# A change to a kernel

A Trainium2 kernel in raw Bass. Each change is traced through the code before it is run; then its result is given, and at the end why.

## The inputs

From the reference program:

~~~python
D_MODEL = 1024
BATCH = 1
SEQ = 512
DEPTH = 2
N_A_LAYERS = DEPTH // 2
N_B_LAYERS = DEPTH - N_A_LAYERS
FOX_HEADS = 16
FOX_HEAD_DIM = D_MODEL // FOX_HEADS
FOX_WIDTH = FOX_HEADS * FOX_HEAD_DIM
FOX_IN_COLS = 3 * FOX_WIDTH + FOX_HEADS
MLA_HEADS = 8
QK_NOPE_DIM = 128
QK_ROPE_DIM = 64
V_HEAD_DIM = 128
Q_LORA_RANK = 384
KV_LORA_RANK = 256
ROPE_BASE = 10000.0
D_FF = 4 * D_MODEL
Q_BLOCK = 128
EPS = 1e-6
DEPTH_2 = 1
N_BRANCH = 4
MIX = D_MODEL // 4
ML_HEADS = 4
ML_DH = MIX // ML_HEADS
ML_CHUNK = 64
GLA_HEADS = 4
GLA_DH = MIX // GLA_HEADS
GLA_RANK = 16
GLA_TAU = 16.0
GLA_CHUNK = 16
CONF_WIDTH = 31
SC_WIDTH = 3
FFN_WIDTH = 3
FFN_HIDDEN = ((8 * D_MODEL // 3 + 255) // 256) * 256
IN_WIDTH = sum(w for _, w in IN_SPLITS)
_drawn_inputs = setup_inputs
def setup_inputs(seed=0):
    out = dict(first_inputs(seed))
    for name, value in second_inputs(seed + 1).items():
        if name != "x":
            out[name + "_2"] = value
    return out
def setup_inputs(seed=0):
    import zlib
    import numpy as np
    out = dict(_drawn_inputs(seed))
    spreads = {}
    factors = {'norm_mix_g': 3.139,
     'kv_norm_g': 8.0,
     'mla_kv_a_norm_g': 7.94,
     'mla_q_a_norm_g': 8.0,
     'tm_post_g_2': 3.706,
     'cm_pre_g_2': 2.943,
     'cm_post_g_2': 4.022,
     'ml_i_bias_2': 64.0,
     'ml_f_bias_2': 51.592,
     'ml_norm_g_2': 8.0,
     'gla_a_bias_2': 6.506,
     'gla_norm_g_2': 8.0,
     'conf_dw_b_2': 8.0,
     'conf_ln_g_2': 8.0,
     'conf_ln_b_2': 44.5,
     'conf_out_b_2': 30.17,
     'merge_gate_b_2': 8.0}
    for name, (base, spread) in spreads.items():
        noise = np.random.default_rng([zlib.crc32(name.encode()), seed]).standard_normal(out[name].shape)
        drawn = base * np.exp(spread * noise) if base else spread * noise
        out[name] = __import__('jax').numpy.asarray(drawn.astype(out[name].dtype))
    for name, factor in factors.items():
        out[name] = (out[name] * factor).astype(out[name].dtype)
    return out
~~~

## The kernel

This version passes the check below. Parts that the changes do not touch are left out, as marked.

~~~python
from contextlib import ExitStack
import numpy as np
import concourse.bass as bass
from concourse import mybir
F32 = mybir.dt.float32
F32R = mybir.dt.float32r
BF16 = mybir.dt.bfloat16
I32 = mybir.dt.int32
ACT = mybir.ActivationFunctionType
ALU = mybir.AluOpType
AX_X = mybir.AxisListType.X
P = 128
T = 512
D = 1024
KT = D // P
PANEL = KT * P
# ... lines 17 to 47 left out
BRANCHES = 4
# ... lines 49 to 60 left out
PANEL0, at = {}, 0
for _name, _n in RUNS:
    PANEL0[_name] = at
    at += _n
N_PANELS = at
W_O_AT, EARLY_AT = (0, 1, 2, 3, 6, 7, 10, 11), (4, 5, 8, 9)
# ... lines 67 to 83 left out
N_VEC = at
# ... lines 85 to 96 left out
        for part in range(3):
# ... lines 98 to 131 left out
    for part in (conf, sc, ml, gla):
# ... lines 133 to 144 left out
    first = np.cumsum((0,) + FFN2_CHUNKS)
# ... lines 146 to 203 left out
class Steps:
    def __init__(self, sem):
        self.sem, self.count, self.moved = sem, 0, 0
    def mark(self, ins):
        ins.then_inc(self.sem, 1)
        self.count += 1
        return self.moved + self.count
# ... lines 211 to 217 left out
def program(nc, d, out, crow):
    with ExitStack() as ctx:
        def sb(name, shape, dt=F32):
            return ctx.enter_context(nc.sbuf_tensor(name, shape, dt))
        def sem(name):
            return ctx.enter_context(nc.semaphore(name))
        x = sb("x", [P, KT, T])
        b_hi = [sb(f"b_hi{i}", [P, KT, T], F32R) for i in range(3)]
        with nc.sbuf_tensor("early", [P, KT, T], F32) as early:
            pass
        b_lo = [sb(f"b_lo{i}", [P, KT, T], F32R) for i in (2, 0, 1)]
        b_lo = [b_lo[1], b_lo[2], b_lo[0]]
        w_raw = [sb(f"w_raw{i}", [P, PANEL]) for i in range(2)]
        w_hi = [sb(f"w_hi{i}", [P, PANEL], F32R) for i in range(2)]
        w_lo = [sb(f"w_lo{i}", [P, PANEL], F32R) for i in range(2)]
        vec = sb("vec", [P, N_VEC])
# ... lines 234 to 241 left out
        bank = [ctx.enter_context(nc.psum_tensor(f"bank{i}", [P, T], F32)) for i in range(8)]
        acc = bank[0:2]
# ... lines 244 to 316 left out
        merged = [ar(5), ar(6)]
# ... lines 318 to 327 left out
        def gate_at(j, m, b):
            return early_gate[BRANCHES * j + b] if isinstance(j, int) and j < 2 else gate[m][b]
# ... lines 330 to 335 left out
        early_hi, early_lo = ([b[1][:, 2 * p:2 * p + 2, :].rearrange("p a t -> p (a t)") for p in range(EARLY_W)]
                              for b in (b_hi, b_lo))
        narrow_hi, narrow_lo = ([e[1][:, h * PANEL // 2:(h + 1) * PANEL // 2] for h in range(2)] for e in (early_hi, early_lo))
        up_bank = acc + s_bank[0:2]
        hid_a, hid_v = ar(8), ar(9)
        ml_s_std = ar(31)
        rmin, rsum, rinv = small[:, 0:8], small[:, 8:16], small[:, 16:24]
        P_AT = [P * i * (i + 1) // 2 for i in range(QB)]
# ... lines 344 to 353 stand in the diff
        prep_hi, prep_lo = sem("prep_hi"), sem("prep_lo")
        norm_sum, norm_rstd, root_ln = sem("norm_sum"), sem("norm_rstd"), sem("root_ln")
        f_mm, f_abs, f_ln, f_cum = (sem(n) for n in ("f_mm", "f_abs", "f_ln", "f_cum"))
        crow_out, ones_set = sem("crow_out"), sem("ones_set")
        crow_in = [sem("crow_in0"), sem("crow_in1")]
# ... lines 359 to 366 left out
        dve_step = sem("dve_step")
# ... lines 368 to 391 left out
        gate_early, gate_done, branch_read, merge_out, merge_hi, merge_lo = (
            sem(n) for n in ("gate_early", "gate_done", "branch_read", "merge_out", "merge_hi", "merge_lo"))
# ... lines 394 to 398 left out
        TILE0, before = {}, 0
# ... lines 400 to 402 left out
        FREE0 = dict(TILE0, w_o=TILE0["mix_in"], ffn2=TILE0["mix_in"] + KT)
# ... lines 404 to 413 left out
        HID0 = {"ff_a": 0, "ff_b": FF_CHUNKS * KT, "ffn2": 2 * FF_CHUNKS * KT}
        HID_AT = [sum(FFN2_CHUNKS[:c]) for c in range(len(FFN2_CHUNKS))]
        FFN2_STEPS, first = [], 0
# ... lines 417 to 419 left out
        wflat = d["wstream"]
        block = ctx.enter_context(nc.Block())
        def load_x(eng, i):
            w = KT * T // X_PARTS
            eng.dma_start(x[:].rearrange("p k t -> p (k t)")[:, i * w:(i + 1) * w], d["xT"][:, i * w:(i + 1) * w])\
# ... lines 425 to 438 stand in the diff
            def load_run(first, n):
                assert first % 2 == 0 and n % 2 == 0
                with sp.Fori(first // 2, (first + n) // 2) as half:
                    for s in range(2):
                        load(s, 2 * half + s, (2 * half + s) * (P * PANEL), PANEL)
            n_ada, ada0 = 6 * KT, PANEL0["ff_a"] + KT
            load_run(2, ada0 - 2)
            sp.wait_ge(s_ready, 3 * FOX_HEADS)
            with sp.Fori(0, n_ada // 2) as half:
                for s in range(2):
                    load(s, 2 * half + (ada0 + s), (2 * half + (ada0 + s)) * (P * PANEL), PANEL)
                    sp.wait_ge(ada_done, 2 * half + s)
                    sp.dma_start(ada_w[s], d["ada"][bass.ds((2 * half + s) * P, P), :]).then_inc(ada_in[s], 16)
            load_run(ada0 + n_ada, PANEL0["mla"] - ada0 - n_ada)
            base = PANEL0["mla"] * P * PANEL
            with sp.Fori(0, MLA_HEADS) as h:
                load(0, 2 * h + PANEL0["mla"], h * (P * (Q_COLS + KV_COLS)) + base, Q_COLS)
                load(1, 2 * h + (PANEL0["mla"] + 1), h * (P * (Q_COLS + KV_COLS)) + (base + P * Q_COLS), KV_COLS)
            base += MLA_HEADS * P * (Q_COLS + KV_COLS)
            with sp.Fori(0, (PANEL0["mix_in"] - PANEL0["mla_out"]) // 2) as half:
                for s in range(2):
                    load(s, 2 * half + (PANEL0["mla_out"] + s), (2 * half + s) * (P * PANEL) + base, PANEL)
# ... lines 461 to 473 left out
            with sp.Fori(0, KT) as k:
                sp.wait_ge(x_done, k + (2 * KT + 1))
                sp.dma_start(out[:, bass.ds(k * T, T)], x[:, bass.ds(k, 1), :].rearrange("p a t -> p (a t)"))\
                  .then_inc(out_done, 16)
            sp.wait_ge(out_done, 16 * KT)
        @block.gpsimd
        def _(pool):
# ... lines 481 to 498 left out
            pool.dma_start(rope, d["rope"]).then_inc(rope_in, 16)
            pool.dma_start(fold_t[:, 0:P], d["fold"]).then_inc(rope_in, 16)
            pool.wait_ge(hid_lo, HID0["ffn2"])
# ... lines 502 to 515 left out
        def _(pe):
            def products(dst, slot, n, rhs_hi, rhs_lo, at, step, width=P, before_k=None):
                for k in range(n):
                    if before_k is not None:
                        before_k(k)
                    c = at + k * step
                    whi, wlo = w_hi[slot][:, c:c + width], w_lo[slot][:, c:c + width]
                    nc.tensor.matmul(dst, whi, rhs_hi(k), start=(k == 0), stop=False)
                    nc.tensor.matmul(dst, whi, rhs_lo(k), start=False, stop=False)
                    last = nc.tensor.matmul(dst, wlo, rhs_hi(k), start=False, stop=(k == n - 1))
                return last
            def panel_ready(g):
                pe.wait_ge(w_lo_done, g + 1)
# ... lines 529 to 531 left out
            def tile(g, t, slot, buf, n=KT, before_k=None, free=None):
                panel_ready(g)
                bank_free(t if free is None else free)
                products(acc[slot][:], slot, n, lambda k: b_hi[buf][:, k, :],
                         lambda k: b_lo[buf][:, k, :], 0, P, before_k=before_k).then_inc(mm_done, 1)
            def begin(run, s, buf, k0, k1):
# ... lines 538 to 547 left out
                if k1 == KT:
                    last.then_inc(mm_done, 1)
# ... lines 550 to 561 left out
            def ready_k(base):
                return lambda k: pe.wait_ge(prep_lo, base + k + 1)
            def sum_squares(norm, prepared, squares=ssum):
                pe.wait_ge(prep_lo, prepared)
# ... lines 566 to 618 left out
            def fox_tile(g, slot, before_k=None):
                tile(g, g, slot, 0, before_k=before_k)
            def forget_gates():
                pe.wait_ge(const_in, 16 * N_CONST)
# ... lines 623 to 630 left out
            def pair_logits(a, m, part):
                if not (isinstance(a, int) and a == 0 and part == 0):
                    pe.wait_ge(row_min, 6 * a + (2 * part - 1))
# ... lines 634 to 645 left out
            def pair_context(a, vm, c_end):
                pe.wait_ge(t_free, c_end)
                for kb in range(QB):
                    w = T - P * kb
                    for h in range(2):
                        rows = slice(FOX_DH * h, FOX_DH * (h + 1))
# ... lines 652 to 659 left out
                    pe.wait_ge(p_ready, 2 * a + (h + 1))
                    turn_free(c + i)
                    turn_unit(pair_probs[m][h], u, (bank + i) % 2).then_inc(t_ready, 1)
            def fox_step(pp, m, attend=True, late=True, start=False):
# ... lines 664 to 672 stand in the diff
                    turn_pair(p - 2, m, ((0, 2), (1, 0)), c, o)
                if attend:
                    pe.wait_ge(acc_free, 3 * p - 1)
                    pair_logits(p - 1, o, 0)
                    turn_values(3 * p - 1, c + 2 if late else 0, o if late else 0)
                fox_tile(3 * p + 1, o)
# ... lines 679 to 686 left out
                fox_tile(3 * p + 2, m)
# ... lines 688 to 715 left out
            def ffn(run, buf, hid, norm):
                for i, (what, c) in enumerate(FF_ORDER):
                    if what == "u":
                        segment(run, i * KT, KT, buf,
                                lead=(lambda: sum_squares(norm, PREP0[norm] + KT)) if i == 0 else None,
                                before_k=ready_k(PREP0[norm]) if i == 0 else None)
                    else:
                        first = HID0[run] + c * KT
                        segment(run, i * KT, KT, hid[c % 2],
                                before_k=lambda k, first=first: pe.wait_ge(hid_lo, first + k + 1))
# ... lines 726 to 732 left out
            def rope_keys():
                pe.wait_ge(acc_free, t0 + QKT + KVKT + 1)
                pe.wait_ge(rope_in, 32)
                nc.tensor.matmul(s_bank[0][:], fold_t[:, 0:P], kr_raw, start=True, stop=True).then_inc(kr_mm, 1)
            def mla_step(h, m, project=True, attend=True, late=True):
# ... lines 738 to 742 left out
                if project:
                    panel_ready(g)
                    for i, at in enumerate((0, NOPE)):
                        bank_free(t + i)
                        products(acc[i][:], 0, QKT, lambda k: b_hi[2][:, k, :], lambda k: b_lo[2][:, k, :],
                                 at, NOPE + 2 * ROPE).then_inc(mm_done, 1)
# ... lines 749 to 756 left out
                if project:
                    panel_ready(g + 1)
                    for i, at in enumerate((0, NOPE)):
                        bank_free(t + 2 + i)
                        products(acc[i][:], 1, KVKT, lambda k: b_hi[2][:, QKT + k, :],
                                 lambda k: b_lo[2][:, QKT + k, :], at, NOPE + VDIM).then_inc(mm_done, 1)
# ... lines 763 to 776 left out
            pe.wait_ge(acc_free, TILE0["mla_out"] - 1)
# ... lines 778 to 792 left out
            for f in range(KT):
# ... lines 794 to 802 left out
                if f % (KT // 2) == KT // 2 - 1:
                    last.then_inc(mm_done, 1)
                last = nc.tensor.matmul(acc[0][:], early_hi[0][:, w], b_lo[0][:, f, :], start=False, stop=(f == KT - 1),
                                        skip_group_check=True)
            last.then_inc(mm_done, 1)
            pe.wait_ge(x_sum, KT + 2)
            sum_squares("final", PREP0["final"] + KT)
            def mix_tile(i, slot):
# ... lines 811 to 813 left out
                products(acc[slot][:], slot, KT, lambda k: b_hi[0][:, k, :], lambda k: b_lo[0][:, k, :], 0, P)\
                    .then_inc(mm_done, 1)
# ... lines 816 to 832 left out
            def feature_sum(src, ready, count, done):
                pe.wait_ge(ready, count)
# ... lines 835 to 1007 left out
            def branch_tiles(j, m):
                panel_ready(5 * j + (g0 + (BRANCHES if isinstance(j, int) and j == KT - 1 else 2 * BRANCHES)))
                for b in range(BRANCHES):
# ... lines 1011 to 1013 left out
                    else:
                        pe.wait_ge(branch_read, 4 * j + (b - 3))
                    products(branch_bank[b][:], m, 2, lambda k: b_hi[1][:, 2 * b + k, :], lambda k: b_lo[1][:, 2 * b + k, :],
                             2 * b * P, P).then_inc(mm_done, 1)
# ... lines 1018 to 1028 left out
            pe.wait_ge(branch_read, BRANCHES * (KT - 1) + 1)
            for j in range(KT):
                tile(PANEL0["w_o"] + W_O_AT[j], TILE0["w_o"] + j, j % 2, 2,
                     before_k=(lambda k: pe.wait_ge(merge_lo, k + 1)) if j == 0 else None, free=FREE0["w_o"] + j)
# ... lines 1033 to 1036 left out
            def first_hidden():
# ... lines 1038 to 1046 left out
                def third(p, f):
                    ins = nc.tensor.matmul(up_bank[p][:], early_hi[p][:, f * P:(f + 1) * P], b_lo[0][:, f, :], start=False,
                                           stop=(f == KT - 1), skip_group_check=True)
                    if f == KT - 1:
                        ins.then_inc(mm_done, 1)
# ... lines 1052 to 1063 left out
                for s in range(2):
                    panel_ready(g0 + EARLY_W + s)
                    pe.wait_ge(acc_free, f0 + s + 1)
                    products(acc[s][:], s, KT, lambda k: b_hi[0][:, k, :], lambda k: b_lo[0][:, k, :], 0, P).then_inc(mm_done, 1)
                with pe.Fori(EARLY_W // 2 + 1, FFN2_CHUNKS[0]) as half:
                    for s in range(2):
                        tile(2 * half + (g0 + s), 2 * half + (TILE0["ffn2"] + s), s, 0, free=2 * half + (f0 + s))
            for what, c, first in FFN2_STEPS:
# ... lines 1072 to 1076 left out
                else:
                    segment("ffn2", first, KT, 1 + c % 2, depth=n,
                            before_k=lambda k, at=at: pe.wait_ge(hid_lo, at + k + 1))
            sum_squares("ffn_y", PREP0["ffn_y"] + KT)
        @block.scalar
        def _(act):
            def split(half, slot, width, used, to=None):
                act.wait_ge(w_in[slot], 16 * half + 16)
                if used is not None:
                    act.wait_ge(mm_done, used)
                to = w_hi[slot][:, 0:width] if to is None else to
                nc.scalar.activation(to, w_raw[slot][:, 0:width], ACT.Copy).then_inc(w_hi_done, 1)
# ... lines 1089 to 1114 left out
            def prepare(np, src, tile_free, k, s, gain, dst, width=D):
                if tile_free is not None:
                    act.wait_ge(acc_free, tile_free)
                if not (isinstance(np, int) and np < 2):
                    act.wait_ge(prep_lo, np - 1)
                for buf, at, g in zip(dst[0], dst[1], gain):
                    g_col = vec[:, bass.ds(k + VEC[g], 1)]
                    act.activation(b_hi[buf][:, bass.ds(k + at, 1), :].rearrange("p a t -> p (a t)"), src, ACT.Copy,
# ... lines 1123 to 1129 left out
            def inverse_root(dst, mean, bias, done):
                act.wait_ge(root_ln, roots.mark(act.activation(dst, mean, ACT.Ln, bias=bias)))
                act.activation(dst, dst, ACT.Exp, scale=-0.5).then_inc(done, 1)
            def root(norm, dst=rstd, bias=eps):
                act.wait_ge(norm_sum, NORM[norm] + 1)
                inverse_root(dst, c_bank[:], bias, norm_rstd)
            def ready_root():
                act.preload_act_table_set("natural_log_exp_and_others")
# ... lines 1138 to 1150 stand in the diff
                if k >= 2:
                    act.wait_ge(start_sum, k - 1)
                act.activation(sq[k % 2], x[:, k, :], ACT.Square).then_inc(start_sq, 1)
                if k == 3:
                    split(0, 1, PANEL, None)
# ... lines 1156 to 1167 left out
            def read_probs(n, m, c, par):
                if not (isinstance(n, int) and n < 2):
                    act.wait_ge(pv_done, n - 1)
                for u, (at, w) in enumerate(((0, T), (T, T), (2 * T, T // 2))):
                    act.wait_ge(t_ready, c + (u + 1))
                    act.activation(probs_t[m][:, at:at + w], t_bank[(par + u) % 2][:, 0:w], ACT.Copy).then_inc(t_free, 1)
            def read_values(m, c, par):
                act.wait_ge(t_ready, c + 1)
                act.activation(v_tok[m], t_bank[par][:], ACT.Copy).then_inc(t_free, 1)
# ... lines 1177 to 1180 left out
            def pair_exponentials(a, m, part):
                for h in range(2):
                    act.wait_ge(row_min, 6 * a + (2 * part + h + 1))
# ... lines 1184 to 1188 left out
            def read_pair(a, units, c, bank):
                for i, (h, u) in enumerate(units):
# ... lines 1191 to 1194 left out
                    act.activation(probs_t[h][:, at:at + w], t_bank[(bank + i) % 2][:, 0:w], ACT.Copy).then_inc(t_free, 1)
# ... lines 1196 to 1245 left out
            def ffn(run, hid, before, norm, last_mid):
                for i, (what, c) in enumerate(FF_ORDER):
                    t0 = TILE0[run] + i * KT
                    def square(j, s, t0=t0, c=c):
# ... lines 1250 to 1255 left out
                        act.activation(b_hi[hid[c % 2]][:, bass.ds(j, 1), :].rearrange("p a t -> p (a t)"), ff_s[s],
                                       ACT.Copy).then_inc(sq_hi, 1)
# ... lines 1258 to 1330 left out
            def squares_of(norm, src, ready, count):
                def mid(j, s):
                    act.wait_ge(prep_lo, j + (PREP0[norm] - 1))
# ... lines 1334 to 1389 left out
            def conf_high():
# ... lines 1391 to 1394 left out
                for i in range(2):
                    act.wait_ge(ln_act, i + 1)
                    act.activation(b_hi[1][:, 4 + i, :], conf_u[i], ACT.Copy).then_inc(ln_hi, 1)
            def short_high():
                for j in range(2):
                    act.wait_ge(sc_out, j + 1)
                    act.activation(b_hi[1][:, 6 + j, :], sc_u[j], ACT.Copy).then_inc(sc_hi, 1)
            def values_read(first, dst, src):
                for i in range(2):
                    act.wait_ge(v_turned, first + i + 1)
                    act.activation(dst[i], src[i][:], ACT.Copy).then_inc(v_read, 1)
# ... lines 1406 to 1442 left out
            def high(i, src):
                act.wait_ge(head_out, i + 1)
                act.activation(b_hi[1][:, i, :], src, ACT.Copy).then_inc(head_hi, 1)
# ... lines 1446 to 1490 left out
            def keys_read(c):
                act.wait_ge(kd_turned, c + 1)
                act.activation(gla_b[c], s_bank[2][:], ACT.Copy).then_inc(kd_read, 1)
# ... lines 1494 to 1505 left out
            def gate_kept(n):
                act.wait_ge(mm_done, t0 + n + 1)
# ... lines 1508 to 1544 left out
            def gate_of(j, m, b):
                early = isinstance(j, int) and j < 2
                bank = s_bank[(BRANCHES * j + b) % 2] if early else gate_bank[b]
                act.wait_ge(mm_done, 8 * j + (t0 + b - 3))
                if not early:
                    act.wait_ge(branch_read, 4 * j + (b - 7))
                act.activation(gate_at(j, m, b), bank[:], ACT.Sigmoid,
                               bias=vec[:, bass.ds(j + (VEC["gate_b"] + b * KT), 1)]).then_inc(gate_done, 1)
            def merged_high(j, m):
# ... lines 1554 to 1559 stand in the diff
                act.wait_ge(x_done, KT)
                act.activation(sq_x[m], x_tile(k), ACT.Square).then_inc(res_sq, 1)
            def merge_tile(j, jj, m):
                for p, used in enumerate((-8, -4, -3, -2, -1)):
                    i = 5 * m + p - 1
                    split(5 * jj + (half0 + i // 2), i % 2, PANEL, 8 * j + (t0 + used))
# ... lines 1566 to 1569 left out
                    if p == 2:
                        x_squares(j - 2, m)
            gate_of(1, 1, 2)
            gate_of(1, 1, 3)
            merge_tile(2, 1, 0)
            merge_tile(3, 1, 1)
            with act.Fori(2, KT // 2) as jj:
# ... lines 1577 to 1585 stand in the diff
                act.wait_ge(prep_lo, j + (PREP0["mix_y"] - 1))
                act.wait_ge(mm_done, j + (TILE0["w_o"] + 1))
                act.activation(sq[s], acc[s][:], ACT.Square).then_inc(prep_hi, 1)
                act.activation(ar(y_at + j), acc[s][:], ACT.Copy, scale=gain).then_inc(u_out, 1)
# ... lines 1590 to 1605 stand in the diff
            early_split(0)
            mixed(1)
            early_split(1)
            w_o_split(4, t0 + 3)
            mixed(2)
            w_o_split(5, t0 + 4)
# ... lines 1612 to 1614 left out
            w_o_split(6, t0 + 5)
            mixed(4)
            w_o_split(7, t0 + 6)
            mixed(5)
            mixed(6)
            split(up0 + 2, 0, PANEL, t0 + 7)
            mixed(7)
            root("mix_y")
            split(up0 + 2, 1, PANEL, t0 + 8)
# ... lines 1624 to 1630 left out
            for what, c, first in FFN2_STEPS:
# ... lines 1632 to 1634 left out
                if what == "u":
                    def tap(j, is_v, t0=t0, hid_j=hid0 - HID0["ffn2"], last=2 * HID_T, bank=acc):
                        act.wait_ge(mm_done, 2 * j + (t0 + is_v + 1))
                        w_at = VEC["ffn_w"] + 2 * last + is_v * HID_T + hid_j
                        if not (isinstance(j, int) and j == 0 and hid_j == 0):
                            act.wait_ge(hid_lo if is_v else hid_out, j + (hid_j + (HID0["ffn2"] if is_v else 0)))
                        act.activation(hid_v if is_v else hid_a, bank[is_v][:], ACT.Copy,
                                       scale=vec[:, bass.ds(j + w_at, 1)]).then_inc(tap_last, 1)
# ... lines 1643 to 1690 left out
        def _(dve):
            steps = Steps(dve_step)
            def own(ins):
                dve.wait_ge(dve_step, steps.mark(ins))
            def split(half, slot, width=PANEL, early=None):
                dve.wait_ge(w_hi_done, 2 * half + (slot + 1))
                lo, hi = (w_lo[slot][:, 0:width], w_hi[slot][:, 0:width]) if early is None else early
                dve.tensor_tensor(lo, w_raw[slot][:, 0:width], hi.bitcast(F32), ALU.subtract).then_inc(w_lo_done, 1)
# ... lines 1699 to 1735 left out
            def clear(squares=ssum):
                own(dve.memset(squares, 0.0))
            def prepare(np, src, k, s, gain, dst, squares=ssum):
                dve.wait_ge(prep_hi, np + 1)
                for buf, at, g in zip(dst[0], dst[1], gain):
                    g_col = vec[:, bass.ds(k + VEC[g], 1)]
                    dve.scalar_tensor_tensor(b_tile(b_lo[buf], k + at), src, g_col,
                                             b_tile(b_hi[buf], k + at).bitcast(F32), ALU.mult, ALU.subtract)
                if not (isinstance(np, int) and np == 0):
                    dve.wait_ge(prep_lo, np)
                dve.tensor_tensor(squares, squares, sq[s], ALU.add).then_inc(prep_lo, 1)
            def prepare_x(norm, gain, dst):
                return lambda j, s: prepare(j + PREP0[norm], x_tile(j), j, s, gain, dst)
            def root_set(norm):
                dve.wait_ge(norm_rstd, NORM[norm] + 1)
            def add_to_x(t0):
                def evac(j, s):
# ... lines 1753 to 1759 stand in the diff
                    dve.wait_ge(x_in[k // (KT // X_PARTS)], 16)
# ... lines 1761 to 1768 stand in the diff
            dve.wait_ge(ws_hi_done, 1)
            dve.tensor_tensor(ws_lo, ws_raw, ws_hi.bitcast(F32), ALU.subtract).then_inc(ws_lo_done, 1)
            for k in range(KT):
                dve.wait_ge(start_sq, k + 1)
                if k:
                    dve.wait_ge(start_sum, k)
                dve.tensor_tensor(ssum, ssum, sq[k % 2], ALU.add).then_inc(start_sum, 1)
# ... lines 1776 to 1787 left out
            def normalise(n, m):
                dve.wait_ge(p_exp, 3 * n + 3)
                own(dve.reciprocal(rinv[:, 4 * m:4 * m + 4], rsum[:, 4 * m:4 * m + 4]))
                for qb in range(QB):
                    part = probs[m][:, P_AT[qb]:P_AT[qb] + P * (qb + 1)]
# ... lines 1793 to 1804 left out
            def sum_forget_gates():
# ... lines 1806 to 1809 left out
                dve.tensor_tensor_scan(z, fz[1], a, 0.0, ALU.mult, ALU.add).then_inc(f_cum, 1)
            def pair_rows(dst, t, slot, scale):
                dve.wait_ge(mm_done, t + 1)
                dve.scalar_tensor_tensor(dst, acc[slot][:], scale, rstd, ALU.mult, ALU.mult).then_inc(acc_free, 1)
            def pair_minima(a, m, part):
                for h in range(2):
                    dve.wait_ge(s_ready, 6 * a + (2 * part + h + 1))
# ... lines 1817 to 1824 left out
            def pair_normalise(a, m, h):
                dve.wait_ge(p_exp, 6 * a + (h + 5))
                own(dve.reciprocal(rinv[:, 4 * h:4 * h + 4], rsum[:, 4 * h:4 * h + 4]))
                for qb in range(QB):
                    part = pair_probs[m][h][:, P_AT[qb]:P_AT[qb] + P * (qb + 1)]
                    last = dve.tensor_scalar(part, part, rinv[:, 4 * h + qb:4 * h + qb + 1], None, ALU.mult)
                last.then_inc(p_ready, 1)
            def fox_step(pp, m, attend=True, late=True):
# ... lines 1833 to 1858 left out
                dve.wait_ge(mm_done, 3 * p + 3)
                if attend:
                    dve.wait_ge(t_ready, 7 * p - 8 if late else 1)
                dve.tensor_tensor(v_t, acc[m][:], rstd, ALU.mult).then_inc(acc_free, 1)
# ... lines 1863 to 1883 left out
            def conditions():
                dve.wait_ge(ada_done, 6 * KT)
                own(dve.tensor_tensor(mod[:], mod[:], vec[:, VEC["ada_b"]:VEC["ada_b"] + 6 * KT], ALU.add))
                for i, gain, plus in ((1, "tm_pre_g", 1.0), (2, "tm_post_g", 0.0), (4, "cm_pre_g", 1.0), (5, "cm_post_g", 0.0)):
                    part = mod[:, i * KT:(i + 1) * KT]
                    last = dve.scalar_tensor_tensor(part, part, plus, vec[:, VEC[gain]:VEC[gain] + KT], ALU.add, ALU.mult)
                own(last)
                part = mod[:, KT:2 * KT]
                dve.tensor_tensor(part, part, vec[:, VEC["final_g"]:VEC["final_g"] + KT], ALU.mult).then_inc(mod_ready, 1)
            def ffn(run, hid, evac, post, norm, last_post, beside):
                for i, (what, c) in enumerate(FF_ORDER):
                    t0 = TILE0[run] + i * KT
                    def relu(j, s, t0=t0, c=c):
                        n = j + (HID0[run] + c * KT)
                        dve.wait_ge(mm_done, j + (t0 + 1))
                        if not (isinstance(n, int) and n < 2):
                            dve.wait_ge(ff_sq, n - 1)
                        dve.scalar_tensor_tensor(ff_t[s], acc[s][:], 0.0, rstd, ALU.max, ALU.mult).then_inc(acc_free, 1)
                    def low(j, s, c=c):
                        n = j + (HID0[run] + c * KT)
                        dve.wait_ge(sq_hi, n + 1)
                        dve.tensor_tensor(b_tile(b_lo[hid[c % 2]], j), ff_s[s],
                                          b_tile(b_hi[hid[c % 2]], j).bitcast(F32), ALU.subtract).then_inc(hid_lo, 1)
# ... lines 1907 to 1948 left out
            def low_tile(i):
                dve.wait_ge(mm_done, t0 + i + 1)
                dve.tensor_tensor(low[i], acc[i % 2][:], rstd, ALU.mult).then_inc(acc_free, 1)
# ... lines 1952 to 2087 left out
            def short(i):
# ... lines 2089 to 2093 left out
                for tap in range(1, SC_W):
                    ins = dve.scalar_tensor_tensor(sc_u[i], sc_pad[:, at + tap:at + tap + T], col("sc_w", 2 * tap + i),
# ... lines 2096 to 2110 left out
            def long_taps(first, turns, tap0):
                with dve.Fori(0, turns) as half:
                    steps.enter(half, 4 * TAPS)
                    for s in range(2):
                        split(half + (half0 + first // 2), s)
                        for t in range(TAPS):
                            for i in range(2):
                                dve.wait_ge(dve_step, steps.moved + steps.count - 1)
# ... lines 2119 to 2172 left out
            def head_low(i, src):
                dve.wait_ge(head_hi, i + 1)
                dve.tensor_tensor(b_lo[1][:, i, :], src, b_hi[1][:, i, :].bitcast(F32), ALU.subtract).then_inc(head_lo, 1)
# ... lines 2176 to 2195 left out
            dve.wait_ge(dve_step, steps.count)
# ... lines 2197 to 2260 left out
            half0, t0 = PANEL0["merge"] // 2, TILE0["merge"]
            def branches(j, m):
                for b in range(BRANCHES):
                    g = gate_at(j, m, b)
                    ahead = BRANCHES * (1 if isinstance(j, int) and j == KT - 1 else 2)
                    dve.wait_ge(mm_done, 8 * j + (t0 + ahead + b + 1))
                    dve.wait_ge(gate_done, 4 * j + (b + 1))
                    if b == 2:
                        bias = vec[:, bass.ds(j + VEC["conf_out_b"], 1)]
                        ins = dve.scalar_tensor_tensor(g, branch_bank[b][:], bias, g, ALU.add, ALU.mult)
# ... lines 2271 to 2281 stand in the diff
                dve.tensor_tensor(b_tile(b_lo[2], j), merged[m], b_tile(b_hi[2], j).bitcast(F32), ALU.subtract)\
                   .then_inc(merge_lo, 1)
            def x_sums(k, m):
                dve.wait_ge(res_sq, k + 1)
                if isinstance(k, int) and k == 0:
                    dve.tensor_copy(ssum_x, sq_x[m]).then_inc(res_sum, 1)
                else:
                    dve.wait_ge(res_sum, k)
                    dve.tensor_tensor(ssum_x, ssum_x, sq_x[m], ALU.add).then_inc(res_sum, 1)
            def merge_tile(j, jj, m):
                for p in range(5):
# ... lines 2293 to 2298 left out
                    if p == 3:
                        x_sums(j - 2, m)
            merge_tile(2, 1, 0)
            merge_tile(3, 1, 1)
            with dve.Fori(2, KT // 2) as jj:
                steps.enter(jj - 2, 4)
                merge_tile(2 * jj, jj, 0)
# ... lines 2306 to 2315 stand in the diff
                    dve.tensor_copy(y_tile(j), acc[s][:]).then_inc(acc_free, 1)
                return evac
            def mixed_sums(j):
                s = j % 2
                def into(sums, src):
                    return dve.tensor_tensor(sums, sums, src, ALU.add) if j else dve.tensor_copy(sums, src)
                dve.wait_ge(prep_hi, j + (PREP0["mix_y"] + 1))
                dve.wait_ge(prep_lo, j + PREP0["mix_y"])
                into(ssum, sq[s]).then_inc(prep_lo, 1)
                dve.wait_ge(u_out, j + 1)
                if j:
                    dve.wait_ge(xu_sum, j)
                product = steps.mark(dve.tensor_tensor(x_u, x[:, j, :], ar(y_at + j), ALU.mult))
                dve.wait_ge(acc_free, j + (FREE0["w_o"] + 1))
# ... lines 2330 to 2344 stand in the diff
            early_split(0)
            mixed_sums(1)
            early_split(1)
            w_o_split(4)
            mixed_sums(2)
            w_o_split(5)
# ... lines 2351 to 2353 left out
            w_o_split(6)
            mixed_sums(4)
            w_o_split(7)
            mixed_sums(5)
            mixed_sums(6)
            split(up0 + 2, 0)
# ... lines 2360 to 2362 left out
            own(dve.tensor_tensor(cm_mean, mean_bank[0][:], rstd, ALU.mult))
            dve.wait_ge(mix_mean, 2)
            own(dve.scalar_tensor_tensor(cm_mean, mean_bank[1][:], 2.0, cm_mean, ALU.mult, ALU.add))
# ... lines 2366 to 2371 left out
            def x_new(k):
                dve.wait_ge(dve_step, to_add[k])
                dve.tensor_tensor(x[:, k, :], x[:, k, :], ar(y_at + k), ALU.add).then_inc(x_done, 1)
# ... lines 2375 to 2388 left out
            def add_normed(scale):
# ... lines 2390 to 2393 left out
                for k in range(KT):
                    now, v = v, scaled(k + 1) if k + 1 < KT else None
                    dve.wait_ge(dve_step, now)
                    dve.scalar_tensor_tensor(x[:, k, :], y[k], mod[:, scale * KT + k:scale * KT + k + 1], x[:, k, :],
                                             ALU.mult, ALU.add).then_inc(x_done, 1)
            lead0 = lead1 = nothing
            for what, c, first in FFN2_STEPS:
                n, f0 = FFN2_CHUNKS[c], FREE0["ffn2"] + first
                half0, t0 = (PANEL0["ffn2"] + first) // 2, TILE0["ffn2"] + first
                if what == "u":
                    def taps(j, is_v, f0=f0, hid_j=HID_AT[c], bank=acc):
                        dst = hid_v if is_v else hid_a
                        dve.wait_ge(tap_last, 2 * j + (2 * hid_j + is_v + 1))
                        for tap in (1, 0):
                            back = FFN_W - 1 - tap
                            w = vec[:, bass.ds(j + (VEC["ffn_w"] + tap * 2 * HID_T + is_v * HID_T + hid_j), 1)]
                            ins = dve.scalar_tensor_tensor(dst[:, back:T], bank[is_v][:, 0:T - back], w, dst[:, back:T],
# ... lines 2411 to 2454 left out
                else:
                    def add_to_y(j, s, t0=t0):
                        dve.wait_ge(mm_done, j + (t0 + 1))
                        dve.tensor_tensor(y_tile(j), acc[s][:], y_tile(j), ALU.add).then_inc(acc_free, 1)
# ... lines 2459 to 2488 left out
~~~

## The check

Each version is built for the chip and then run in the instruction-level simulator with its race detector on. The run must end, and the outputs must be finite and agree with the reference within bounds. A version can fail by a data race, a semaphore race, a deadlock, NaN or inf, wrong values, a read of memory that it has not written, or a refusal by the build. The simulator fills memory that was never written with NaN and refuses most reads of bytes that still belong to an earlier tile. The race detector takes semaphore waits and drains, with what follows from them, as order. Queue order serves between TensorE's matmuls and transposes, except in the row-tile case below; on another engine it does not order a compute instruction's write after an earlier compute instruction's read, whatever the distance. It also counts as data races, when nothing orders them, two engines on one PSUM bank and 32-partition quadrant, reads included; two matmuls from different row tiles of one tiling mode into one bank and quadrant; and two Pool instructions in which different Q7 cores both read or both write the same 16 partitions, the cores being counted from each operand's start partition. A wait on an engine's compute instruction covers its earlier compute instructions. Most reads of SBUF or PSUM bytes last written under another tensor's name are refused, padding included.

## Change 1, to the kernel above

~~~diff
--- before.py
+++ after.py
@@ -344,10 +344,11 @@
         FOX_PARTS = (((3, 0),), ((2, 0), (0, 3 * P)), ((1, 0),))
         TURNS = ((0,), (1, 3), (2,))
         T_AT = [0, P * QB, 2 * P * QB, P * (2 * QB - 1)]
-        const_in, vec_in, rope_in = sem("const_in"), sem("vec_in"), sem("rope_in")
+        const_in, gain_in, vec_in, rope_in = (sem(n) for n in ("const_in", "gain_in", "vec_in", "rope_in"))
         X_PARTS = 4
         x_in = [sem(f"x_in{i}") for i in range(X_PARTS)]
         w_in = [sem("w_in0"), sem("w_in1")]
+        w_first, first_hi, first_lo = sem("w_first"), sem("first_hi"), sem("first_lo")
         w_hi_done, w_lo_done = sem("w_hi_done"), sem("w_lo_done")
         ws_hi_done, ws_lo_done = sem("ws_hi_done"), sem("ws_lo_done")
         mm_done, acc_free = sem("mm_done"), sem("acc_free")
@@ -425,14 +426,17 @@
                .then_inc(x_in[i], 16)
         @block.sync
         def _(sp):
-            sp.dma_start(vec[:], d["vecs"]).then_inc(vec_in, 16)
+            sp.dma_start(vec[:, 0:KT], d["vecs"][:, 0:KT]).then_inc(gain_in, 16)
             def load(slot, g, at, width):
                 if not (isinstance(g, int) and g < 2):
                     sp.wait_ge(w_lo_done, g - 1)
                 src = wflat[bass.ds(at, P * width)].rearrange("(p c) -> p c", p=P)
                 sp.dma_start(w_raw[slot][:, 0:width], src).then_inc(w_in[slot], 16)
-            load(0, 0, 0, PANEL)
+            first = wflat[0:P * PANEL].rearrange("(p c) -> p c", p=P)
+            sp.dma_start(w_raw[0][:, 0:PANEL // 2], first[:, 0:PANEL // 2]).then_inc(w_first, 16)
+            sp.dma_start(w_raw[0][:, PANEL // 2:PANEL], first[:, PANEL // 2:PANEL]).then_inc(w_in[0], 16)
             sp.dma_start(ws_raw, d["wsmall"]).then_inc(const_in, 16)
+            sp.dma_start(vec[:, KT:N_VEC], d["vecs"][:, KT:N_VEC]).then_inc(vec_in, 16)
             load(1, 1, P * PANEL, PANEL)
             sp.dma_start(ident[:], d["ident"]).then_inc(const_in, 16)
             sp.dma_start(mask_q[:], d["mask_q"]).then_inc(const_in, 16)
@@ -664,9 +668,19 @@
                 p = 2 * pp + m
                 c = 7 * p - 11
                 o = 1 - m
-                fox_tile(3 * p, m, ready_k(0) if start else None)
                 if start:
+                    def ready(k):
+                        if k == 0:
+                            pe.wait_ge(first_lo, 1)
+                        if k == KT // 2:
+                            panel_ready(0)
+                        pe.wait_ge(prep_lo, k + 1)
+                    products(acc[0][:], 0, KT, lambda k: b_hi[0][:, k, :], lambda k: b_lo[0][:, k, :], 0, P, before_k=ready)\
+                        .then_inc(mm_done, 1)
                     forget_gates()
+                else:
+                    fox_tile(3 * p, m)
+                if start:
                     pe.wait_ge(start_sum, KT)
                     sum_squares("fox", KT)
                 if late:
@@ -1138,13 +1152,18 @@
             for i in range(X_PARTS):
                 load_x(act, i)
             ready_root()
-            act.wait_ge(vec_in, 16)
+            act.wait_ge(gain_in, 16)
             for k in range(KT):
                 if k % (KT // X_PARTS) == 0:
                     act.wait_ge(x_in[k // (KT // X_PARTS)], 16)
                 act.activation(b_hi[0][:, k, :], x[:, k, :], ACT.Copy, scale=col("mix_g0", k)).then_inc(prep_hi, 1)
+                if k == 0:
+                    act.wait_ge(w_first, 16)
+                    act.activation(w_hi[0][:, 0:PANEL // 2], w_raw[0][:, 0:PANEL // 2], ACT.Copy).then_inc(first_hi, 1)
                 if k == 1:
-                    split(0, 0, PANEL, None)
+                    act.wait_ge(w_in[0], 16)
+                    act.activation(w_hi[0][:, PANEL // 2:PANEL], w_raw[0][:, PANEL // 2:PANEL], ACT.Copy).then_inc(w_hi_done, 1)
+            act.wait_ge(vec_in, 16)
             act.wait_ge(const_in, 16 * N_CONST)
             act.activation(ws_hi, ws_raw, ACT.Copy).then_inc(ws_hi_done, 1)
             for k in range(KT):
@@ -1554,6 +1573,8 @@
                 act.wait_ge(merge_out, j + 1)
                 act.activation(b_hi[2][:, bass.ds(j, 1), :].rearrange("p a t -> p (a t)"), merged[m], ACT.Copy)\
                    .then_inc(merge_hi, 1)
+            def w_o_split(j, used):
+                split((PANEL0["w_o"] + W_O_AT[j]) // 2, j % 2, PANEL, used)
             def x_squares(k, m):
                 if not (isinstance(k, int) and k < 2):
                     act.wait_ge(res_sum, k - 1)
@@ -1577,9 +1598,8 @@
                 merge_tile(2 * jj, jj, 0)
                 merge_tile(2 * jj + 1, jj, 1)
             split(half0 + (5 * KT - 1) // 2, 1, PANEL, t0 + 8 * KT - 8)
+            w_o_split(0, TILE0["w_o"] - BRANCHES)
             merged_high(KT - 2, 0)
-            for k in range(KT - 2, KT):
-                x_squares(k, k % 2)
             ready_root()
             def mixed(j):
                 s, gain = j % 2, mod[:, 2 * KT + j:2 * KT + j + 1]
@@ -1590,16 +1610,14 @@
                 if j >= 2:
                     act.wait_ge(u_sum, j - 1)
                 act.activation(sq_u[s], acc[s][:], ACT.Square, scale=gain).then_inc(acc_free, 1)
-            def w_o_split(j, used):
-                split((PANEL0["w_o"] + W_O_AT[j]) // 2, j % 2, PANEL, used)
             def early_split(p):
                 split((PANEL0["w_o"] + EARLY_AT[p]) // 2, p % 2, PANEL, None, early_hi[p])
             t0 = TILE0["w_o"]
             up0 = PANEL0["ffn2"] // 2
-            up0 = PANEL0["ffn2"] // 2
-            w_o_split(0, t0 - BRANCHES)
             w_o_split(1, t0)
             merged_high(KT - 1, 1)
+            for k in range(KT - 2, KT):
+                x_squares(k, k % 2)
             w_o_split(2, t0 + 1)
             mixed(0)
             w_o_split(3, t0 + 2)
@@ -1753,7 +1771,7 @@
                     dve.wait_ge(mm_done, j + (t0 + 1))
                     dve.tensor_tensor(x_tile(j), acc[s][:], x_tile(j), ALU.add).then_inc(acc_free, 1)
                 return evac
-            dve.wait_ge(vec_in, 16)
+            dve.wait_ge(gain_in, 16)
             clear()
             for k in range(KT):
                 if k % (KT // X_PARTS) == 0:
@@ -1761,8 +1779,12 @@
                 dve.wait_ge(prep_hi, k + 1)
                 dve.scalar_tensor_tensor(b_lo[0][:, k, :], x[:, k, :], col("mix_g0", k), b_hi[0][:, k, :].bitcast(F32),
                                          ALU.mult, ALU.subtract).then_inc(prep_lo, 1)
-                if k == 1:
-                    split(0, 0)
+                if k < 2:
+                    part = slice(k * PANEL // 2, (k + 1) * PANEL // 2)
+                    dve.wait_ge((first_hi, w_hi_done)[k], 1)
+                    dve.tensor_tensor(w_lo[0][:, part], w_raw[0][:, part], w_hi[0][:, part].bitcast(F32), ALU.subtract)\
+                       .then_inc((first_lo, w_lo_done)[k], 1)
+            dve.wait_ge(vec_in, 16)
             dve.wait_ge(const_in, 16 * N_CONST)
             dve.tensor_copy(ident_b[:], ident[:])
             dve.tensor_copy(mask_b[:], mask_q[:])
@@ -2271,11 +2293,15 @@
                     else:
                         ins = dve.tensor_tensor(g, branch_bank[b][:], g, ALU.mult)
                     ins.then_inc(branch_read, 1)
-                if not (isinstance(j, int) and j < 2):
-                    dve.wait_ge(merge_hi, j - 1)
+                    if b == 2:
+                        if not (isinstance(j, int) and j < 2):
+                            dve.wait_ge(merge_hi, j - 1)
+                        dve.wait_ge(branch_read, 4 * j + 2)
+                        both = steps.mark(dve.tensor_tensor(merged[m], gate_at(j, m, 0), gate_at(j, m, 1), ALU.add))
+                dve.wait_ge(branch_read, 4 * j + 3)
+                dve.wait_ge(dve_step, both)
+                own(dve.tensor_tensor(merged[m], merged[m], gate_at(j, m, 2), ALU.add))
                 dve.wait_ge(branch_read, 4 * j + BRANCHES)
-                own(dve.tensor_tensor(merged[m], gate_at(j, m, 0), gate_at(j, m, 1), ALU.add))
-                own(dve.tensor_tensor(merged[m], merged[m], gate_at(j, m, 2), ALU.add))
                 dve.tensor_tensor(merged[m], merged[m], gate_at(j, m, 3), ALU.add).then_inc(merge_out, 1)
             def merged_low(j, m):
                 dve.wait_ge(merge_hi, j + 1)
@@ -2306,10 +2332,11 @@
                 merge_tile(2 * jj + 1, jj, 1)
             steps.leave(KT // 2 - 2)
             split(half0 + (5 * KT - 1) // 2, 1)
+            def w_o_split(j):
+                split((PANEL0["w_o"] + W_O_AT[j]) // 2, j % 2)
             branches(KT - 2, 0)
+            w_o_split(0)
             merged_low(KT - 2, 0)
-            for k in range(KT - 2, KT):
-                x_sums(k, k % 2)
             def keep(t0):
                 def evac(j, s):
                     dve.wait_ge(mm_done, j + (t0 + 1))
@@ -2330,15 +2357,14 @@
                 into(ssum_u, sq_u[s]).then_inc(u_sum, 1)
                 dve.wait_ge(dve_step, product)
                 into(ssum_xu, x_u).then_inc(xu_sum, 1)
-            def w_o_split(j):
-                split((PANEL0["w_o"] + W_O_AT[j]) // 2, j % 2)
             def early_split(p):
                 split((PANEL0["w_o"] + EARLY_AT[p]) // 2, p % 2, early=(early_lo[p], early_hi[p]))
             up0 = PANEL0["ffn2"] // 2
-            w_o_split(0)
             branches(KT - 1, 1)
             w_o_split(1)
             merged_low(KT - 1, 1)
+            for k in range(KT - 2, KT):
+                x_sums(k, k % 2)
             w_o_split(2)
             mixed_sums(0)
             w_o_split(3)
~~~

### Trace

1. Hunks in diff order.
 - Semaphores: adds `gain_in`, `w_first`, `first_hi`, `first_lo`.
 - SP: `vec` arrives in two DMAs (columns 0:8 and 8:N_VEC), and panel 0 in two DMAs of 512 columns.
 - PE: the first fox tile is written out with `ready(k)`.
 - ACT start: waits `gain_in` and splits panel 0 in halves at k = 0 and k = 1. `vec_in` is waited after the loop.
 - ACT merge tail: `w_o_split(0)` goes ahead of `merged_high(6)`, and x squares 6 and 7 go behind `merged_high(7)`.
 - DVE start: mirrors the halves.
 - DVE `branches`: the first add of `merged[m]` moves between b = 2 and b = 3.
 - DVE tail: `w_o_split(0)` goes before `merged_low(6)`, and `x_sums` 6 and 7 go after `merged_low(7)`.

2. Gain columns. ACT and DVE read `col("mix_g0", k)`, k = 0..7, after `gain_in` >= 16, which is the full increment of one DMA. This is right only if `VEC["mix_g0"]` is 0. The VEC table is left out, so the column stays open; the slice width KT matches one gain. The second DMA writes bytes from column 8 on, disjoint from those being read. Both engines wait `vec_in` before any printed later use. Pool's early lines are left out.

3. Panel 0 halves. `w_first` reaches 16 from half 0 and `w_in[0]` reaches 16 from half 1. Does `w_in[0]` still fit `16 * half + 16`? One DMA per panel increments it, so panel 2 brings it to 32. `load(0, 2, ...)` waits `w_lo_done` >= 1, which comes from DVE's second half. That instruction follows ACT's wait on `w_in[0]`, so no two DMAs on that semaphore are in flight. The Trainium skill's warning about two flying DMAs sharing one semaphore does not bite. The overwrite of `w_raw[0]` is also ordered: `w_lo_done` = 1 covers DVE's first half, and DVE waited `w_hi_done` >= 1, which covers both ACT reads.

4. Start order by hand. ACT: prep_hi 1, first_hi 1, prep_hi 2, w_hi_done 1, prep_hi 3 and on. DVE: waits prep_hi 1, gives prep_lo 1; waits first_hi, gives first_lo; waits prep_hi 2, gives prep_lo 2; waits w_hi_done 1, gives w_lo_done 1. The slices are 0:512 and 512:1024. PE reads column k*128: k = 0..3 stays below 512 under `first_lo` >= 1, and k = 4 calls `panel_ready(0)`, which is w_lo_done >= 1. No cycle. `first_lo` carries the order to the `w_hi` half through DVE's wait on `first_hi`.

5. PE dropped `bank_free(0)` through `tile`. Its body is left out. This is the kernel's first printed use of `acc[0]` and mm_done still gains one, so no earlier tile has to be drained. For the non-start case `fox_tile(3 * p, m)` passes None, as before.

6. `branches` counts. Before: two `own` calls per tile. Now: one `steps.mark` and one `own`, still two, so `steps.enter(jj - 2, 4)` for two tiles holds, and `leave` as well.

7. RAW in `branches`, middle tile j = 4. Products b = 0, 1, 2 bring branch_read to 17, 18, 19. The add of gates 0 and 1 waits 4*4+2 = 18, so both products have landed. The second add waits 19 and `dve_step` for `both`; the third waits 20 after `own`. For j = 0 the values are 2, 3, 4 and for j = 7 they are 30, 31, 32. All reads are closed.

8. WAR on `merged[m]`. DVE queue order does not place a write after an earlier read. Is the read by `merged_low(j - 2)` covered? The old wait was branch_read 4j+4; the new one is 4j+2, met by product b = 1 of tile j. The tail runs `branches(6)` then `merged_low(6)`, so tile 7 ran `merged_low(5)`, and `merged_low(j-2)` precedes product b = 1 of tile j in the queue. A wait on that product covers it. ACT's read is covered by merge_hi >= j-1.

9. Deadlock from the earlier merge_hi wait? At j = 6 DVE needs merge_hi >= 5, i.e. `merged_high(4)`. The tail begins at `merged_high(6)`, so this one lies in ACT's tile 6, whose gates need branch_read at most 4*6+3-7 = 20, products of tile 4. Nothing there needs product 3 of tile 6. At j = 7 it needs `merged_high(5)` in ACT's tile 7, whose gates need at most 24, products of tile 5. Both progress.

10. Gate overwrite: `gate_of(j + 2, m, b)` waits branch_read 4j+b+1, which does not cover the adds. The remaining guard has to come from `merge_out` or a later DVE split; the placing inside ACT's `merge_tile` is left out. `merge_out` is still on the last add, and every add still precedes whatever follows `branches`, so either guard keeps its reach.

11. `w_o_split(0)` early. ACT waits mm_done >= TILE0["w_o"]-4. With 8 products per j, the DVE waits put branch(6) at mm_done t0+57..60 and branch(7) at t0+61..64, so slot 0's last reader, branch(6), is finished. PE needs branch_read 21+b for it, given by DVE's tile 7. DVE issues its half after `branches(6)` and waits only ACT's split, which stands before `merged_high(6)`. The split order (panel 39, w_o 0, w_o 1) is unchanged on both engines, so the w_hi_done and w_lo_done counts agree.

12. Does the earlier panel let PE write a bank still being read? PE still waits branch_read >= 29 and panel readiness. DVE's split stands after `branches(6)` and ACT's after all the gates, as before. The block between `branches(6)` and `branches(7)` lost only `x_sums`, which reads SBUF. The operands are held by merge_lo k+1.

13. x squares 6 and 7: ACT waits res_sum >= 5 and >= 6; `x_sums` 0..5 in tiles 2..7 give 6. DVE then waits res_sq 7 and 8, and res_sum 6 and 7. ACT order is split 1, high 7, squares, split 2; DVE order is split 1, low 7, sums, split 2. They match. `ready_root()` now precedes Square, but `mixed` runs Square under that set already.

14. Lost ordering: earlier `x_sums(7)` preceded w_o split 0, so ACT's `mixed(0)` was behind it. Now `mixed(0)` may write `sq[0]`, `ar(y_at)` and `sq_u[0]` while DVE reads `sq_x`. This is a race only if `sq_x` shares bytes with them. Those allocations are left out, as is the PE reader of `ssum_x`; `feature_sum(src, ready, count, done)` does carry an explicit wait on its source.

15. Weighing. No printed line yields a fault. The riskiest new access is the early add into `merged[m]`, closed by `dve.wait_ge(branch_read, 4 * j + 2)` together with the merge_hi wait. Remaining doubt: an alias of `sq_x`, the column of `mix_g0`, and four more semaphores. The forecast is a pass.

Verdict before the run: it passes the check (chance of passing: 79 in 100).

### Result

The version passed the check. It also gave the right result on a Trainium2 chip.

## Why change 1 passed

A near version failed with a semaphore race:

~~~text
SemaphoreRace: SP (I-56) increments semaphore 101:vec_in from 16 to 32 and is not ordered after DVE (I-9158)'s wait for it >= 16, which can be met by SP (I-52) (incremented it to 16) and also by this update: on hardware the wait may pass after either.
~~~

From that version to this one:

~~~diff
--- before.py
+++ after.py
@@ -345,5 +345,5 @@
         TURNS = ((0,), (1, 3), (2,))
         T_AT = [0, P * QB, 2 * P * QB, P * (2 * QB - 1)]
-        const_in, vec_in, rope_in = sem("const_in"), sem("vec_in"), sem("rope_in")
+        const_in, gain_in, vec_in, rope_in = (sem(n) for n in ("const_in", "gain_in", "vec_in", "rope_in"))
         X_PARTS = 4
         x_in = [sem(f"x_in{i}") for i in range(X_PARTS)]
@@ -427,5 +427,5 @@
         @block.sync
         def _(sp):
-            sp.dma_start(vec[:, 0:KT], d["vecs"][:, 0:KT]).then_inc(vec_in, 16)
+            sp.dma_start(vec[:, 0:KT], d["vecs"][:, 0:KT]).then_inc(gain_in, 16)
             def load(slot, g, at, width):
                 if not (isinstance(g, int) and g < 2):
@@ -1153,5 +1153,5 @@
                 load_x(act, i)
             ready_root()
-            act.wait_ge(vec_in, 16)
+            act.wait_ge(gain_in, 16)
             for k in range(KT):
                 if k % (KT // X_PARTS) == 0:
@@ -1164,5 +1164,5 @@
                     act.wait_ge(w_in[0], 16)
                     act.activation(w_hi[0][:, PANEL // 2:PANEL], w_raw[0][:, PANEL // 2:PANEL], ACT.Copy).then_inc(w_hi_done, 1)
-            act.wait_ge(vec_in, 32)
+            act.wait_ge(vec_in, 16)
             act.wait_ge(const_in, 16 * N_CONST)
             act.activation(ws_hi, ws_raw, ACT.Copy).then_inc(ws_hi_done, 1)
@@ -1615,5 +1615,4 @@
             t0 = TILE0["w_o"]
             up0 = PANEL0["ffn2"] // 2
-            up0 = PANEL0["ffn2"] // 2
             w_o_split(1, t0)
             merged_high(KT - 1, 1)
@@ -1773,5 +1772,5 @@
                     dve.tensor_tensor(x_tile(j), acc[s][:], x_tile(j), ALU.add).then_inc(acc_free, 1)
                 return evac
-            dve.wait_ge(vec_in, 16)
+            dve.wait_ge(gain_in, 16)
             clear()
             for k in range(KT):
@@ -1786,5 +1785,5 @@
                     dve.tensor_tensor(w_lo[0][:, part], w_raw[0][:, part], w_hi[0][:, part].bitcast(F32), ALU.subtract)\
                        .then_inc((first_lo, w_lo_done)[k], 1)
-            dve.wait_ge(vec_in, 32)
+            dve.wait_ge(vec_in, 16)
             dve.wait_ge(const_in, 16 * N_CONST)
             dve.tensor_copy(ident_b[:], ident[:])
~~~

The place that could most easily have broken is the arrival of `vec` in two DMAs. The line that keeps it right is `sp.dma_start(vec[:, 0:KT], d["vecs"][:, 0:KT]).then_inc(gain_in, 16)`, paired with `act.wait_ge(gain_in, 16)` and `dve.wait_ge(gain_in, 16)`. Each semaphore is then raised by one DMA, so 16 has one meaning.

In the near version both DMAs raised `vec_in`. The message names the DVE wait for >= 16 (I-9158) and two SP updates: I-52, which brings the semaphore to 16, and I-56, which brings it to 32. They are likely the gain DMA and the `vec[:, KT:N_VEC]` DMA. SP waits on nothing between them, so nothing orders I-56 after the wait, nor after the increment by I-52 that the wait counts.

The deciding rule is in the message, and the Trainium skill's DMA page agrees: two DMAs in flight on one semaphore can fill each other's count, since each adds 16 in parts. The wait could pass with gain columns not landed, so the hazard is real on hardware; that version on a chip: not run. The later `wait_ge(vec_in, 32)` would have been met only by both.

`w_in[0]` is also raised repeatedly, but its next DMA waits `w_lo_done` >= 1, behind ACT's wait. The early add into `merged[m]` is held by `dve.wait_ge(branch_read, 4 * j + 2)`.

The trace in hindsight. The forecast was right. Step 2 decided it, with "the full increment of one DMA"; step 3 applied the shared-semaphore rule by name to `w_in[0]`, though not to `vec_in`. The recount holds: `branch_read` 17, 18, 19 at j = 4, `mm_done` offsets 57..60 and 61..64, `res_sum` 6 before the tail, two `dve_step` marks per tile. Steps 2, 5, 8, 9, 10 and 14 leaned in part on left-out lines: the `VEC` table, `bank_free`, the `merge_tile` bodies and the allocation of `sq_x`. The pass settles, for the simulator's check, the column of `mix_g0`, the `sq_x` alias doubt and the semaphore count. The correct chip run is reported separately and supports the values only for what was run.

To carry over. When one load is split into two DMAs so that a consumer can start on the first part, check that the parts raise different semaphores, or that the second is issued only after every wait on the first's value or after the first's full increment has been waited for.
